# A change to a kernel

A Trainium2 kernel in raw Bass. Each change is traced through the code before it is run; then its result is given, and at the end why.

## The inputs

From the reference program:

~~~python
D_MODEL = 1024
BATCH = 1
SEQ = 256
DEPTH = 2
SSD_HEADS = 16
SSD_HEAD_DIM = 64
SSD_INNER = SSD_HEADS * SSD_HEAD_DIM
SSD_GROUPS = 2
SSD_STATE = 128
SSD_CONV = 4
SSD_CHUNK = 128
SSD_CONV_CH = SSD_INNER + 2 * SSD_GROUPS * SSD_STATE
DT_MIN = 1e-3
DT_MAX = 1e-1
SGU_WIDTH = 1024
SGU_GROUPS = 8
SGU_GROUP_DIM = SGU_WIDTH // SGU_GROUPS
SGU_CHUNK = 128
MLA_HEADS = 16
MLA_Q_RANK = 256
MLA_KV_RANK = 128
MLA_NOPE = 64
MLA_ROPE = 32
MLA_V = 64
MLA_QK = MLA_NOPE + MLA_ROPE
MLA_WIDTH = MLA_HEADS * MLA_V
ATTN_BLOCK = 128
ROPE_BASE = 10000.0
N_BRANCH = 3
IN_SSD = 2 * SSD_INNER + 2 * SSD_GROUPS * SSD_STATE + SSD_HEADS
IN_SGU = 2 * SGU_WIDTH
IN_MLA = MLA_Q_RANK + MLA_KV_RANK + MLA_ROPE
IN_GATE = N_BRANCH * D_MODEL
N_IN = IN_SSD + IN_SGU + IN_MLA + IN_GATE
FFN_DENSE = 2816
N_EXPERTS = 8
TOP_K = 2
FFN_EXPERT = 3584
N_DENSE = (DEPTH + 1) // 2
N_MOE = DEPTH // 2
EPS = 1e-6
LN_EPS = 1e-5
kernel_name = 'hybrid_ssd_sgu_mla_moe_block'
~~~

The reference program's inputs, by name, type and shape:

~~~text
x: float32 [1, 256, 1024]
mix_norm_g: float32 [2, 1024]
w_in: float32 [2, 1024, 8112]
conv_w: float32 [2, 4, 1536]
conv_b: float32 [2, 1536]
dt_bias: float32 [2, 16]
a_log: float32 [2, 16]
d_skip: float32 [2, 16]
ssd_norm_g: float32 [2, 1024]
sgu_ln_g: float32 [2, 1024]
sgu_ln_b: float32 [2, 1024]
sgu_w: float32 [2, 8, 128, 128]
sgu_b: float32 [2, 8, 128]
q_norm_g: float32 [2, 256]
w_uq: float32 [2, 256, 1536]
kv_norm_g: float32 [2, 128]
w_ukv: float32 [2, 128, 2048]
q_head_g: float32 [2, 96]
k_head_g: float32 [2, 96]
w_br_ssd: float32 [2, 1024, 1024]
w_br_sgu: float32 [2, 1024, 1024]
w_br_mla: float32 [2, 1024, 1024]
w_out: float32 [2, 1024, 1024]
ffn_norm_g: float32 [2, 1024]
ffn_w_gate: float32 [1, 1024, 2816]
ffn_w_up: float32 [1, 1024, 2816]
ffn_w_down: float32 [1, 2816, 1024]
router_w: float32 [1, 1024, 8]
moe_w_gate: float32 [1, 8, 1024, 3584]
moe_w_up: float32 [1, 8, 1024, 3584]
moe_w_down: float32 [1, 8, 3584, 1024]
~~~

## The kernel

This version passes the check below. Parts that the changes do not touch are left out, as marked.

~~~python
from contextlib import ExitStack
import concourse.bass as bass
from concourse import mybir
ALU = mybir.AluOpType
ACT = mybir.ActivationFunctionType
F32 = mybir.dt.float32
I32 = mybir.dt.int32
F32R = mybir.dt.float32r
AX = mybir.AxisListType
P = 128
NT = 2
D = 1024
KD = D // P
# ... lines 14 to 24 left out
N = 512
SLOT = KD * N
# ... lines 27 to 32 left out
LAT = 416
# ... lines 34 to 48 left out
def mixer_panels():
    out = [(f"xbc{n}", "in", C_XBC + N * n, N) for n in range(3)]
    out += [("lat", "in", C_LAT, LAT_DT)]
    out += [("u0", "in", C_U, N)]
    out += [("uq", "uq", 0, HEADS * QK), ("ukv", "ukv", 0, HEADS * 2 * HD)]
# ... lines 54 to 56 left out
    for b, br in enumerate(("ssd", "sgu", "mla")):
# ... lines 58 to 61 left out
    return out
def psum_jobs():
    j = ["vec"] + [f"ht{t}{h}" for t in range(NT) for h in range(2)]
# ... lines 65 to 72 stand in the diff
    j += ["v10", "v11", "yd10", "yd11"] + [f"z{n}{t}" for n in range(2) for t in range(NT)]
    j += ["wt0", "wt1", "lng0", "lng1", "lnb0", "lnb1"]
    j += closing("ssd")
# ... lines 76 to 79 left out
    for kind, i in attention_order():
        if kind != "quarter":
            j += [f"{kind}{i}"]
        elif i[1] == 3:
# ... lines 84 to 93 left out
        for panel, first in CLAIMED_BEFORE.items():
# ... lines 95 to 99 left out
def place_banks():
    bank, turn = {}, 0
# ... lines 102 to 106 left out
        elif name in TURN_BANKS:
# ... lines 108 to 140 left out
def quarters_before():
# ... lines 142 to 148 left out
    assert not waiting
    return out
PANELS = mixer_panels()
JOBS = psum_jobs()
JOB = {name: i for i, name in enumerate(JOBS)}
assert len(JOB) == len(JOBS)
SPREAD = ("gate_sgu0", "gate_sgu1", "br_sgu0", "br_sgu1", "gate_mla0")
# ... lines 156 to 159 left out
assert sorted(CLAIMS) == sorted(JOBS)
# ... lines 161 to 164 left out
BANK_USE = {name: sum(BANK[n] == BANK[name] for n in CLAIMS[:i]) for i, name in enumerate(CLAIMS)}
RING = 3
MOE_RING = 7
DENSE_PANELS = [(c, min(N, FFN_DENSE - c)) for c in range(0, FFN_DENSE, N)]
MOE_PANELS = [(c, N) for c in range(0, FFN_EXPERT, N)]
LAYER_USES = len(PANELS) + 3 * len(DENSE_PANELS)
LAYER_FILLS = [len(range(s, LAYER_USES, RING)) for s in range(RING)]
assert 3 * len(MOE_PANELS) % MOE_RING == 0
ITEM_USES = 3 * len(MOE_PANELS) // MOE_RING
MIXER_HI_SLOTS = 4
# ... lines 175 to 184 stand in the diff
    for job in JOBS:
        name, last = job[:-1], job[-1]
        if job.startswith("xbc"):
            n = int(last)
# ... lines 189 to 195 stand in the diff
        order += [(use_of[p], r) for p, r in now]
# ... lines 197 to 203 stand in the diff
def pieces_used():
# ... lines 205 to 214 stand in the diff
            used[c] = ("job", name + "1")
    return used
USED = pieces_used()
class Split:
    def __init__(self, widths):
# ... lines 220 to 225 left out
        self.at = {x: u for u, x in enumerate(self.order)}
        self.pieces = []
        self.first = []
        for u, (kind, i) in enumerate(self.order):
# ... lines 230 to 237 left out
MOE = Split([w for _, w in MOE_PANELS])
# ... lines 239 to 241 left out
assert len(MOE.pieces) % HI_SLOTS == 0 and EARLY <= MOE.first[1]
SCATTER_BANKS = (6, 7, 1, 3)
MOE_SLOTS = (4, 5, 6, 2, 0, 1, 3)
SLOT_FREE_AFTER = {4: "yT_mla11", 5: "yT_mla11", 6: "br_mla11", 3: "out11"}
EACH_LAYER = {
# ... lines 247 to 253 stand in the diff
    "mixer_hi_made": len(MIXER_PIECES), "mixer_lo_made": len(MIXER_PIECES),
    "mixer_piece_used": sum(what == "piece" for what, _ in USED.values())}
DENSE_ADDS = {"panel_done": len(DENSE.order), "piece_used": len(DENSE.pieces) - len(DENSE.order),
# ... lines 257 to 260 left out
class Chain:
    def __init__(self, eng, sem):
        self.eng, self.sem, self.n = eng, sem, 0
# ... lines 264 to 266 left out
    def sync(self):
        self.eng.wait_ge(self.sem, self.n)
# ... lines 269 to 271 left out
def hybrid_trunk(nc, A, out):
    with ExitStack() as ctx:
# ... lines 274 to 294 left out
        arena_base = nc.sbuf_base - 4 * free
# ... lines 296 to 305 left out
        slots = [piece(s * SLOT, SLOT)[0] for s in range(MOE_RING)]
        at = RING * SLOT
# ... lines 308 to 310 left out
        kT, _ = piece(at, HEADS, NT * P)
        xin, at = piece(at, 2, 2, NT * P + TAPS - 1)
        xc, at = piece(at, CONV_CHUNKS, NT * P)
        qT, _ = piece(at, HEADS, NT * P)
        xh, at = piece(at, NT, D)
        tmp, _ = piece(at_conv + KD * NT * P, HEADS * QK)
        key_sq, _ = piece(at_conv + KD * NT * P, NT * HEADS * NOPE)
        xs, at = piece(at, NT, D)
        o, _ = piece(at, NT, D)
        q, at = piece(at, NT, HEADS * QK)
        at += 48
        at_k = at
        k, at = piece(at, NT, HEADS * QK)
        v, at = piece(at, NT, HEADS, HD)
        prob, _ = piece(at, 2, N)
# ... lines 326 to 331 stand in the diff
        vs, at = piece(at, NT, D)
        sgu_raw, _ = piece(at, 8, P)
# ... lines 334 to 339 stand in the diff
        prev, _ = piece(at, 2, N)
        xd, _ = piece(at + 2 * N, D)
        merged, at = piece(at, NT, D)
        at_mixer_hi = at
        assert at + MIXER_HI_SLOTS * D <= free
        at = MOE_RING * SLOT
        fn, at = piece(at, NT, D)
        at_sg = at
        sg, at = piece(at, NT, N)
        at_h = at
        h, at = piece(at, NT, N)
        at_xg = at
        xg, at = piece(at, KD, P)
        at_y = at
        at += D
        pick, at = piece(at, NT, P)
        wpick, at = piece(at, NT, P)
        at_place = at
        at += NT * P
        items, at = piece(at, 8, ITEM_SLOTS * EXPERTS)
        pos_item, at = piece(at, NT, ITEM_SLOTS)
        route, at = piece(at, 12, NT, EXPERTS)
        def over(name, base, at, shape):
            return nc.alloc_sbuf_tensor_at(name, [P] + shape, F32R, offset=base + 4 * at)
        w_lo = [over(f"w_lo{s}", arena_base, s * SLOT, [SLOT]) for s in range(MOE_RING)]
        w_item = items[:, 7, 0:NT * (ITEM_SLOTS + 1)].rearrange("p (t i) -> p t i", t=NT)
        at += NT * ITEM_SLOTS
        y_hi = over("y_hi", arena_base, at_y, [D])
        y_lo = [over("y_lo0", arena_base, at_sg + N, [N]), over("y_lo1", arena_base, at_h + N, [N])]
        place_T = over("place_T", arena_base, at_place, [NT, P])
# ... lines 370 to 375 stand in the diff
        yT_hi = over("yT_hi", arena_base, at_k, [KD, NT * P])
        hid_hi = over("hid_hi", arena_base, at, [NT, N])
        hid_lo = over("hid_lo", arena_base, at + NT * N, [NT, N])
        at += 2 * NT * N
        xg_hi = over("xg_hi", arena_base, at, [KD, P])
        at += KD * P
        w_hi = over("w_hi", arena_base, at, [HI_SLOTS, D])
        assert at + HI_SLOTS * D <= free
        s_at = [0]
        def tiny(n):
            s_at[0] += n
            assert s_at[0] <= 512
# ... lines 388 to 425 left out
        before = cst("before", P)
# ... lines 427 to 449 left out
        ring_full = [sem(f"ring_full{s}") for s in range(MOE_RING)]
# ... lines 451 to 457 left out
        bank_full = local("bank_full")
        bank_free = [local(f"bank_free{b}") for b in range(8)]
        dve_steps = local("dve_steps")
        small_in = local("small_in")
        dt_in = local("dt_in")
        S = {name: local(name) for name in (
# ... lines 464 to 470 stand in the diff
            "mixer_hi_made", "mixer_lo_made", "mixer_piece_used", "h_hi_made", "h_lo_made",
            "yT_hi_made", "yT_lo_made", "hi_made", "lo_made", "piece_used", "panel_done", "hT_hi_made", "hT_lo_made",
            "first_tile_made", "mean_inverted", "second_normed", "picked", "w_picked", "y_hi_made", "gathered", "xg_made", "xg_hi_made", "xg_lo_made", "wpickT_full", "wpickT_made",
            "y_copied", "scattered", "added", "dt_exp",
            "logits", "chosen", "ranks", "gap_made", "gap_exp")}
        assert numbers == list(range(numbers[0], numbers[0] + len(numbers)))
        cleared = range(numbers[0], numbers[-1] + 1)
        bank_uses = [sum(bank_of(name) == b for name in JOBS) for b in range(8)]
        splitters = {}
        layer = {}
        def passed(eng, name, n):
            L = layer[id(eng)]
            eng.wait_ge(S[name], L * EACH_LAYER[name] + n)
        def job_done(eng, name):
            L = layer[id(eng)]
# ... lines 486 to 493 stand in the diff
            if c >= MIXER_HI_SLOTS:
                what, n = USED[c - MIXER_HI_SLOTS]
                if what == "job":
# ... lines 497 to 511 stand in the diff
            job_done(eng, name)
            return ps[:, bank_of(name)]
        def give(name, ins):
            ins.then_inc(bank_free[bank_of(name)], 1)
        def given(eng, name):
            keep_ahead(eng, name)
            b = bank_of(name)
            L = layer[id(eng)]
            eng.wait_ge(bank_free[b], L * bank_uses[b] + BANK_USE[name] + 1)
        def wait_panel(eng, split, kind, i, past, before):
            eng.wait_ge(S["panel_done"], before["panel_done"] + past * len(split.order) + split.at[(kind, i)] + 1)
        def split_pieces(eng, split, done_, upto, slot_of, one_piece, wait_full):
# ... lines 524 to 531 left out
        def hidden_free(eng, split, i, tiles, past, before):
            if i > 2 - tiles:
                wait_panel(eng, split, "down", i - (1 if tiles == 2 else 2), past, before)
# ... lines 535 to 538 left out
        def hi_free(eng, split, c, past, before):
            c += past * len(split.pieces)
            if c >= HI_SLOTS:
# ... lines 542 to 544 left out
                if last:
                    eng.wait_ge(S["panel_done"], before["panel_done"] + u + 1)
                else:
                    eng.wait_ge(S["piece_used"], before["piece_used"] + c - HI_SLOTS + 1 - u)
        def halves(name):
            return sorted(((t, hh) for t in range(NT) for hh in range(2)), key=lambda x: JOB[f"{name}{x[0]}{x[1]}"])
        def begin(eng, turn):
            eng.wait_ge(go, turn)
            eng.sem_inc(begun, 1)
# ... lines 554 to 567 left out
        def _(sp):
# ... lines 569 to 571 left out
            for L in range(DEPTH):
                one = slice(L, L + 1)
                def panel(use):
                    name, src, c, width = PANELS[use]
                    s, n = use % RING, use // RING
                    kc = chunks_of.get(src, KD)
                    sp.wait_ge(ring_used[s], L * LAYER_FILLS[s] + n + 1)
                    dst = slot_view(s, kc, width)
                    if name == "lat":
                        with nc.allow_non_contiguous_dma(reason="sixteen columns of each row"):
                            sp.dma_start(dst[:, :, LAT:], W["in"][one, :, :, C_DT:C_DT + HEADS].rearrange(
                                "a p k n -> p (a k) n")).then_inc(dt_in, 16)
                        dst, width = dst[:, :, 0:LAT], LAT
                    sp.dma_start(dst, W[src][one, :, :, c:c + width].rearrange("a p k n -> p (a k) n")
                                 ).then_inc(ring_full[s], 16)
# ... lines 587 to 609 left out
                if L < 1:
                    for u, (kind, i) in enumerate(DENSE.order):
                        c, width = DENSE_PANELS[i]
# ... lines 613 to 621 left out
                        sp.dma_start(dst, w).then_inc(ring_full[s], 16)
            moe_w = {kind: A[f"moe_w_{kind}"][0].rearrange("e (k p) n -> e p k n", p=P) for kind in ("gate", "up", "down")}
            def moe_panel(u, expert):
                kind, p = MOE.order[u]
                c, width = MOE_PANELS[p]
# ... lines 627 to 633 left out
                sp.dma_start(dst, w.rearrange("a p k n -> p (a k) n")).then_inc(ring_full[s], 16)
            for e in range(EXPERTS):
                for u in range(len(MOE.order)):
                    s, n = moe_slot(u), u // MOE_RING
                    if e == 0 and n == 0 and s in SLOT_FREE_AFTER:
                        sp.wait_ge(bank_full, (DEPTH - 1) * len(JOBS) + JOB[SLOT_FREE_AFTER[s]] + 1)
# ... lines 640 to 679 left out
        def _(pe):
# ... lines 681 to 683 left out
            def bank(name):
                n, b = BANK_USE[name], bank_of(name)
                claimed.append(name)
                if n:
                    pe.wait_ge(bank_free[b], layer[id(pe)] * bank_uses[b] + n)
                return ps[:, b]
# ... lines 690 to 692 left out
            def done(ins):
                claimed.remove(JOBS[turn[0]])
                turn[0] += 1
                ins.then_inc(bank_full, 1)
            def release():
                while unreleased:
                    s, signal, n = unreleased.pop(0)
                    pe.wait_ge(signal, n)
                    pe.sem_inc(ring_used[s], 1)
# ... lines 702 to 714 left out
            def ffn(split, tiles, slot_of, lhs, acc, before, before_turn=None, before_down=None, past=0, in_first=None,
# ... lines 716 to 725 left out
                for c, (u, at_, n, ends) in enumerate(split.pieces):
                    kind, i = split.order[u]
                    s, width = slot_of(u), split.widths[i]
# ... lines 729 to 736 left out
                    hi, lo = w_hi[:, c % HI_SLOTS, 0:n], w_lo[s][:, at_:at_ + n]
                    for t in range(tiles):
                        if kind == "down":
                            j = at_ // D
                            a_hi, a_lo = (a[:, hidden_in(i, tiles), :][:, t, j * P:(j + 1) * P] for a in (hid_hi, hid_lo))
# ... lines 742 to 749 left out
                        else:
                            b = ps[:, (0 if kind == "gate" else 2) + t, 0:width]
                            for j in range(n // width):
                                kk = at_ // width + j
                                a_hi, a_lo = lhs(kk, t)
# ... lines 755 to 758 left out
                    last.then_inc(S["panel_done" if ends else "piece_used"], 1)
# ... lines 760 to 779 left out
            for L in range(DEPTH):
                layer[id(pe)] = L
                turn[0] = 0
                use = [0]
                def panel(name):
                    assert PANELS[use[0]][0] == name, (PANELS[use[0]], name)
# ... lines 786 to 793 stand in the diff
                    c = piece_no[0]
                    piece_no[0] += 1
                    passed(pe, "mixer_lo_made", c + 1)
                    return mixer_piece(c)[2:]
                def project(name, lhs, upto=4, between=None):
                    s, _, width = panel(name)
                    banks = [bank(f"{name}{t}") for t in range(NT)]
                    def quarters(first, end):
                        for r in range(first, end):
                            hi, lo = split_piece()
                            for t in range(NT):
                                b = banks[t][:, 0:width]
                                for j in range(2):
                                    kk = 2 * r + j
                                    a_hi, a_lo = lhs(kk, t)
                                    pe.matmul(b, a_hi, hi[:, j, :], start=(kk == 0), stop=False)
# ... lines 810 to 858 left out
                for n in range(3):
                    s, _, _ = panel(f"xbc{n}")
                    for i in range(2):
                        b = bank(f"xbc{2 * n + i}")
                        for j in range(2):
                            hi, lo = split_piece()
# ... lines 865 to 884 left out
                done(last)
                for t in range(NT):
                    passed(pe, "lat_normed", t + 1)
                    turn_over(f"latT{t}", [lat[:, t, c * P:(c + 1) * P] for c in range(3)])
# ... lines 889 to 893 left out
                b = bank("cb")
                for c in range(NT):
                    for g in range(2):
                        at = (2 * c + g) * P
# ... lines 898 to 921 stand in the diff
                given(pe, "bt")
                for g in range(2):
                    done(pe.matmul(bank(f"st{g}")[:], b_tok[:, g, :], xd[:, g * N:(g + 1) * N], start=True, stop=True))
                for g in range(2):
                    given(pe, f"st{g}")
                    done(pe.matmul(bank(f"yo{g}")[:], xc[:, 10 + g, P:2 * P], prev[:, g, :], start=True, stop=True))
                for c in range(NT):
                    for qd in range(4):
                        b = bank(f"rb{c}{qd}")
# ... lines 931 to 934 left out
                        done(last)
# ... lines 936 to 1124 left out
        def _(act):
            def copy_out(name, out_ap, in_ap):
                give(name, act.activation(out_ap, in_ap, ACT.Copy))
            def lead(hi, s, at_, n):
                act.activation(hi, slots[s][:, at_:at_ + n], ACT.Copy).then_inc(S["hi_made"], 1)
# ... lines 1130 to 1159 left out
            for L in range(DEPTH):
                layer[id(act)] = L
                leads = [0]
                def lead_mixer(upto):
                    while leads[0] < min(upto, len(MIXER_PIECES)):
                        c = leads[0]
                        leads[0] += 1
                        s, value, hi, _ = mixer_piece(c)
                        use, r = MIXER_PIECES[c]
                        if r == 0:
                            act.wait_ge(ring_full[s], L * (16 * LAYER_FILLS[s]) + 16 * (use // RING + 1))
# ... lines 1171 to 1173 left out
                        act.activation(hi, value, ACT.Copy).then_inc(S["mixer_hi_made"], 1)
# ... lines 1175 to 1183 left out
                act.activation(xn[:, 1, :], x[:, 1, :], ACT.Copy, scale=rs[:, 1:2]).then_inc(S["second_normed"], 1)
# ... lines 1185 to 1187 left out
                for t in range(NT):
                    for hh in range(2):
                        given(act, f"ht{t}{hh}")
                        cut = (slice(None), slice(4 * hh, 4 * hh + 4), slice(t * P, (t + 1) * P))
                        act.activation(hT_hi[cut], hT[cut], ACT.Copy).then_inc(S["h_hi_made"], 1)
# ... lines 1193 to 1213 left out
                lead_mixer(NEEDED["u00"])
                for t in range(NT):
                    given(act, f"lat{t}")
                    act.activation(vs[:, t, 0:256], lat[:, t, 0:256], ACT.Square, accum_out=ssl[:, t, 0:1])
                    act.activation(vs[:, t, 256:384], lat[:, t, 256:384], ACT.Square, accum_out=ssl[:, t, 1:2]
                                   ).then_inc(S["latsq_made"], 1)
                passed(act, "latmean_made", 1)
                act.activation(rsl, ssl, ACT.Sqrt).then_inc(S["latroot_made"], 1)
                def gelu_u(n):
                    for t in range(NT):
# ... lines 1224 to 1229 stand in the diff
                act.activation(decay, decay, ACT.Exp).then_inc(S["cs_exp"], 1)
                for t in range(NT):
# ... lines 1232 to 1246 stand in the diff
                        copy_out(f"kv{t}{n}", v[:, t, 4 * n:4 * n + 4, :], b[:, :, NOPE:])
                gelu_u(1)
                for g in range(2):
# ... lines 1250 to 1262 left out
                for t in range(NT):
                    act.activation(by(key_sq, h=NOPE)[:, t * HEADS:(t + 1) * HEADS, :], by(k[:, t, :], h=QK)[:, :, 0:NOPE],
                                   ACT.Square).then_inc(S["hsq_made"], 1)
# ... lines 1266 to 1283 left out
                for t in range(NT):
                    for g in range(2):
                        cut = xh[:, t, g * N:(g + 1) * N]
# ... lines 1287 to 1299 left out
                for t in range(NT):
                    for hh in range(2):
                        given(act, f"yT_ssd{t}{hh}")
                        cut = (slice(None), slice(4 * hh, 4 * hh + 4), slice(t * P, (t + 1) * P))
                        act.activation(ssd_hi[cut], yT[cut], ACT.Copy).then_inc(S["yT_hi_made"], 1)
# ... lines 1305 to 1353 left out
                if L < 1:
                    def dense_full(u):
                        act.wait_ge(ring_full[dense_slot(u)], 16 * ((len(PANELS) + u) // RING + 1))
                    def split_half(hh):
                        for t in range(NT):
                            given(act, f"ft{t}{hh}")
                            cut = (slice(None), slice(4 * hh, 4 * hh + 4), slice(t * P, (t + 1) * P))
                            act.activation(hT_hi[cut], hT[cut], ACT.Copy).then_inc(S["hT_hi_made"], 1)
# ... lines 1362 to 1379 left out
            def lead_early(past, before):
                for c in range(EARLY):
                    panel, at_, n, _ = MOE.pieces[c]
# ... lines 1383 to 1388 left out
            act.wait_ge(ring_full[first], 16 * (uses0[first] + 1))
# ... lines 1390 to 1399 left out
            for t in range(NT):
                act.activation(fn[:, t, :], x[:, t, :], ACT.Copy, scale=frs[:, t:t + 1]).then_inc(S["fn_made"], 1)
            def lead_tokens(made):
                act.wait_ge(S["xg_made"], made)
                act.activation(xg_hi[:], xg, ACT.Copy).then_inc(S["xg_hi_made"], 1)
            def place(turned, scattered):
# ... lines 1406 to 1408 left out
                act.activation(place_T[:], by(ps[:, 3, 0:NT * P], h=P), ACT.Copy).then_inc(S["wpickT_made"], 1)
# ... lines 1410 to 1419 left out
            for e in range(STRAIGHT):
                def moe_full(u):
                    s = moe_slot(u)
                    act.wait_ge(ring_full[s], 16 * (e * ITEM_USES + uses0[s] + u // MOE_RING + 1))
# ... lines 1424 to 1432 left out
                act.wait_ge(ring_full[first], 16 * ((e + 1) * ITEM_USES + uses0[first] + 1))
# ... lines 1434 to 1439 left out
            with act.Fori(STRAIGHT, n_items) as item:
                begin(act, item)
                def more_full(u):
                    s = moe_slot(u)
                    act.wait_ge(ring_full[s], item * (16 * ITEM_USES) + 16 * (uses0[s] + u // MOE_RING + 1))
# ... lines 1445 to 1449 left out
                with act.If(item < n_items - 1):
                    act.wait_ge(ring_full[first], item * (16 * ITEM_USES) + 16 * (uses0[first] + 1 + ITEM_USES))
# ... lines 1452 to 1458 left out
        def _(dve):
# ... lines 1460 to 1469 left out
            def ffn(split, tiles, slot_of, before, after=None, tokens=None, early=0, past=0, scale=None, first_ahead=AHEAD):
# ... lines 1471 to 1476 left out
                for i, width in enumerate(split.widths):
# ... lines 1478 to 1482 left out
                    if scale is None:
                        ins = dve.tensor_tensor(h[:, 0:tiles, 0:width], ps[:, 2:2 + tiles, 0:width], sg[:, 0:tiles, 0:width],
                                                ALU.mult)
                    else:
                        for t in range(tiles):
                            ins = dve.scalar_tensor_tensor(h[:, t, 0:width], ps[:, 2 + t, 0:width], scale[:, t:t + 1],
# ... lines 1489 to 1495 left out
                    dve.tensor_tensor(hid_lo[:, hidden_in(i, tiles), 0:width], ps[:, 2:2 + tiles, 0:width],
                                      hid_hi[:, hidden_in(i, tiles), 0:width].bitcast(F32), ALU.subtract).then_inc(S["hid_made"], 1)
# ... lines 1498 to 1505 left out
            for L in range(DEPTH):
                layer[id(dve)] = L
                rests = [0]
                def rest_mixer(upto):
                    while rests[0] < min(upto, len(MIXER_PIECES)):
                        c = rests[0]
                        rests[0] += 1
                        _, value, hi, lo = mixer_piece(c)
                        passed(dve, "mixer_hi_made", c + 1)
                        dve.tensor_tensor(lo, value, hi.bitcast(F32), ALU.subtract).then_inc(S["mixer_lo_made"], 1)
# ... lines 1516 to 1533 left out
                for t in range(NT):
                    for hh in range(2):
                        cut = (slice(None), slice(4 * hh, 4 * hh + 4), slice(t * P, (t + 1) * P))
# ... lines 1537 to 1541 left out
                for i in range(6):
                    given(dve, f"xbc{i}")
                    for tap in range(TAPS):
                        for j in range(2):
# ... lines 1546 to 1550 left out
                            else:
                                ins = dve.scalar_tensor_tensor(xc[:, c, :], src, w, xc[:, c, :], ALU.mult, ALU.add)
# ... lines 1553 to 1574 left out
                for t in range(NT):
                    mark(dve.tensor_scalar(lat[:, t, 0:256], lat[:, t, 0:256], rsl[:, t, 0:1], None, ALU.mult))
                    dve.tensor_scalar(lat[:, t, 256:384], lat[:, t, 256:384], rsl[:, t, 1:2], None, ALU.mult
                                      ).then_inc(S["lat_normed"], 1)
                def turn_key():
# ... lines 1580 to 1589 left out
                    for j, (m, n) in enumerate(((x1, cos), (x2, sin), (x1, sin), (x2, cos))):
# ... lines 1591 to 1593 left out
                    mark(dve.tensor_tensor(key_pe[:, 1, :, halves_[0]], r[0], r[1], ALU.subtract))
# ... lines 1595 to 1601 left out
                for t in range(NT):
                    b = take(dve, f"latT{t}")
                    give(f"latT{t}", dve.tensor_tensor(latT[:, :, t * P:(t + 1) * P], by(b[:, 0:3 * P], h=P),
# ... lines 1605 to 1610 stand in the diff
                                      ).then_inc(S["xs_made"], 1)
                b = take(dve, "bt")
                give("bt", dve.tensor_copy(b_tok, by(b[:, 0:2 * P], h=P)))
# ... lines 1614 to 1623 left out
                def turn_query(t):
                    passed(dve, "hsq_made", t + 1)
# ... lines 1626 to 1628 left out
                    r = tmp[:, 0:4 * HEADS * HALF_ROPE].rearrange("p (a h c) -> p a h c", a=4, h=HEADS)
                    for j, m in enumerate((x1, x2, x1, x2)):
                        mark(dve.tensor_tensor(r[:, j], m, repeat(turning[:, j, t, :], HEADS), ALU.mult))
# ... lines 1632 to 1639 stand in the diff
                    b = take(dve, f"yo{g}")
                    give(f"yo{g}", dve.tensor_tensor(by(xd[:, g * N:(g + 1) * N], h=HD), by(b, h=HD),
                                                     spread(expcs[:, 8 * g:8 * g + 8], HD), ALU.mult))
                for g in range(2):
                    given(dve, f"yo{g}")
                    cut = xh[:, 1, g * N:(g + 1) * N]
                    mark(dve.tensor_tensor(cut, cut, xd[:, g * N:(g + 1) * N], ALU.add))
                given(dve, "cb")
                for c in range(NT):
# ... lines 1649 to 1665 left out
                    for g in range(2):
                        cut = xh[:, c, g * N:(g + 1) * N]
# ... lines 1668 to 1671 left out
                for t in range(NT):
# ... lines 1673 to 1676 left out
                    else:
                        ins.then_inc(S["hmean_made"], 1)
                for n in range(2):
                    for t in range(NT):
                        cut = xh[:, t, n * N:(n + 1) * N]
                        given(dve, f"yd{t}{n}")
                        given(dve, f"z{n}{t}")
                        dve.tensor_tensor(cut, cut, gate[:, t, :], ALU.mult).then_inc(S["y_made"], 1)
# ... lines 1685 to 1706 left out
                for what, op in (("lng", ALU.mult), ("lnb", ALU.add)):
                    rest_mixer(NEEDED["gate_ssd01"])
                    for hh in range(2):
                        b = take(dve, f"{what}{hh}")
                        for t in range(NT):
                            if what == "lnb":
                                given(dve, f"lng{hh}")
                            cut = vs[:, t, hh * N:(hh + 1) * N]
                            ins = dve.tensor_tensor(cut, b, cut, op)
# ... lines 1716 to 1728 left out
                for t in range(NT):
                    for hh in range(2):
                        cut = (slice(None), slice(4 * hh, 4 * hh + 4), slice(t * P, (t + 1) * P))
# ... lines 1732 to 1735 left out
                def turned(name, dst_hi, dst_lo, pairs):
                    for t, hh in pairs:
                        cut = (slice(None), slice(4 * hh, 4 * hh + 4), slice(t * P, (t + 1) * P))
# ... lines 1739 to 1743 left out
                def merge(br, n, tiles=range(NT)):
                    for t in tiles:
                        b = take(dve, f"br_{br}{n}{t}")
                        given(dve, f"gate_{br}{n}{t}")
                        cut = merged[:, t, n * N:(n + 1) * N]
                        if br == "ssd":
                            give(f"br_{br}{n}{t}", dve.tensor_tensor(cut, b, gate[:, t, :], ALU.mult))
                            given(dve, f"br_{br}{n}{t}")
                            dve.tensor_copy(small[:, 509:510], small[:, 510:511]).then_inc(S["gated"], 1)
                        else:
                            give(f"br_{br}{n}{t}", dve.tensor_tensor(gate[:, t, :], b, gate[:, t, :], ALU.mult))
                            given(dve, f"br_{br}{n}{t}")
                            dve.tensor_tensor(cut, cut, gate[:, t, :], ALU.add).then_inc(S["gated"], 1)
                def turn_keys():
# ... lines 1758 to 1764 left out
                    for t in range(NT):
                        ins = dve.tensor_tensor(by(k[:, t, :], h=QK)[:, :, NOPE:], repeat(key_pe[:, 1, t, :], HEADS),
# ... lines 1767 to 1775 left out
                for t in range(NT):
                    for n in range(2):
                        given(dve, f"u{n}{t}")
                    for hh in range(2):
                        b = take(dve, f"mx{t}{hh}")
                        for i in range(4):
                            g = 4 * hh + i
                            cut = u[:, t, g * P:(g + 1) * P]
                            ins = dve.scalar_tensor_tensor(cut, b[:, i * P:(i + 1) * P], col("sgu_b", g), cut,
# ... lines 1785 to 1830 left out
                def add_out(n):
                    for t in range(NT):
                        b = take(dve, f"out{n}{t}")
                        cut = x[:, t, n * N:(n + 1) * N]
# ... lines 1835 to 1840 left out
                def split_half(hh):
                    for t in range(NT):
                        cut = (slice(None), slice(4 * hh, 4 * hh + 4), slice(t * P, (t + 1) * P))
# ... lines 1844 to 1850 left out
                if L < 1:
# ... lines 1852 to 1868 left out
                    for t in range(NT):
                        if t:
                            dve.wait_ge(S["panel_done"], len(DENSE.order))
                        for half in range(2):
                            cut = x[:, t, half * N:(half + 1) * N]
                            dve.tensor_tensor(cut, ps[:, 4 + 2 * t + half], cut, ALU.add).then_inc(x_made, 1)
# ... lines 1875 to 1931 left out
            def rest_of_tokens(hi_made):
                dve.wait_ge(S["xg_hi_made"], hi_made)
                dve.tensor_tensor(xg_lo[:], xg, xg_hi[:].bitcast(F32), ALU.subtract).then_inc(S["xg_lo_made"], 1)
# ... lines 1935 to 1939 left out
            def add_outputs(signal, scattered, weight, halves_signal=(1,)):
                for j in range(4):
                    half, t = j // 2, j % 2
                    dve.wait_ge(S["scattered"], scattered + j + 1)
                    cut = x[:, t, half * N:(half + 1) * N]
                    ins = dve.scalar_tensor_tensor(cut, ps[:, SCATTER_BANKS[j]], weight[t], cut, ALU.mult, ALU.add)
# ... lines 1946 to 2077 left out
~~~

## The check

Each version is built for the chip and then run in the instruction-level simulator with its race detector on. The run must end, and the outputs must be finite and agree with the reference within bounds. A version can fail by a data race, a semaphore race, a deadlock, NaN or inf, wrong values, a read of memory that it has not written, or a refusal by the build. The simulator fills memory that was never written with NaN and refuses most reads of bytes that still belong to an earlier tile. The race detector takes semaphore waits and drains, with what follows from them, as order. Queue order serves between TensorE's matmuls and transposes, except in the row-tile case below; on another engine it does not order a compute instruction's write after an earlier compute instruction's read, whatever the distance. It also counts as data races, when nothing orders them, two engines on one PSUM bank and 32-partition quadrant, reads included; two matmuls from different row tiles of one tiling mode into one bank and quadrant; and two Pool instructions in which different Q7 cores both read or both write the same 16 partitions, the cores being counted from each operand's start partition. A wait on an engine's compute instruction covers its earlier compute instructions. Most reads of SBUF or PSUM bytes last written under another tensor's name are refused, padding included.

## Change 1, to the kernel above

~~~diff
--- before.py
+++ after.py
@@ -65,8 +65,8 @@
     j += [f"xbc{i}" for i in range(6)] + ["lat0", "lat1"]
     j += ["u00", "u01"]
     j += ["cs", "latT0", "latT1"] + [f"xt{t}{h}" for t in range(NT) for h in range(2)] + ["bt", "cb"]
-    j += [f"q{t}{n}" for t in range(NT) for n in range(3)]
-    j += [f"kv{t}{n}" for t in range(NT) for n in range(4)]
+    j += [f"q{t}{n}" for n in range(3) for t in range(NT)]
+    j += [f"kv{t}{n}" for n in range(4) for t in range(NT)]
     j += ["u10", "u11"]
     j += ["st0", "st1", "yo0", "yo1"] + [f"rb0{q}" for q in range(4)]
     j += ["v00", "v01", "yd00", "yd01"] + [f"rb1{q}" for q in range(4)]
@@ -175,10 +175,12 @@
 MIXER_AHEAD = 3
 HI_SLOTS = 6
 AHEAD = 4
-WHOLE = ("uq", "ukv")
+LATENT = {"uq": 3, "ukv": 2}
 EARLY_PIECES = {"mT00": (("br_mla1", 0), ("br_mla1", 1)), "br_mla10": (("br_mla1", 2), ("br_mla1", 3)),
                 "mT01": (("out0", 0), ("out0", 1)), "out00": (("out1", 0), ("out1", 1), ("out0", 2), ("out0", 3)),
                 "ft00": (("out1", 2),), "out10": (("out1", 3),), **BEFORE}
+LATENT_PIECES = {**{f"q0{r}": ("uq", r) for r in range(3)}, **{f"kv0{2 * r}": ("ukv", r) for r in range(2)}}
+LATENT_USED = {**{("uq", r): f"q1{r}" for r in range(3)}, **{("ukv", r): f"kv1{2 * r + 1}" for r in range(2)}}
 def piece_order():
     order, before_job = [], {}
     use_of = {p[0]: use for use, p in enumerate(PANELS)}
@@ -189,7 +191,9 @@
             now = [(f"xbc{n // 2}", 2 * (n % 2)), (f"xbc{n // 2}", 2 * (n % 2) + 1)]
         elif job in EARLY_PIECES:
             now = EARLY_PIECES[job]
-        elif last == "0" and name in use_of and name not in WHOLE + SPREAD:
+        elif job in LATENT_PIECES:
+            now = [LATENT_PIECES[job]]
+        elif last == "0" and name in use_of and name not in SPREAD:
             now = [(name, r) for r in range(4)]
         else:
             now = []
@@ -197,7 +201,7 @@
         before_job[job] = len(order)
     return order, before_job
 MIXER_PIECES, NEEDED = piece_order()
-assert len(MIXER_PIECES) == len(set(MIXER_PIECES)) == 4 * (len(PANELS) - len(WHOLE))
+assert len(MIXER_PIECES) == len(set(MIXER_PIECES)) == 4 * (len(PANELS) - len(LATENT)) + sum(LATENT.values())
 def quarter_end(s):
     panel, r = QUARTERS[s]
     return MIXER_PIECES.index(([p[0] for p in PANELS].index(panel), r)) + 1
@@ -205,10 +209,12 @@
     used, counted = {}, 0
     for c, (use, r) in enumerate(MIXER_PIECES):
         name = PANELS[use][0]
-        ends = name.startswith("xbc") and r % 2 or r == 3
+        ends = name in LATENT or name.startswith("xbc") and r % 2 or r == 3
         counted += not ends
         if not ends:
             used[c] = ("piece", counted)
+        elif name in LATENT:
+            used[c] = ("job", LATENT_USED[(name, r)])
         elif name.startswith("xbc"):
             used[c] = ("job", f"xbc{2 * int(name[3:]) + r // 2}")
         else:
@@ -247,7 +253,7 @@
     "squared": 2, "mean_made": 1, "rooted": 1, "normed": 1, "mean_inverted": 1, "second_normed": 1, "conv_made": 6, "silu_made": 6, "dt_neg": 1, "dt_log": 1,
     "a_exp": 1, "adt_made": 1, "tail_made": 1, "cs_exp": 2, "xs_made": 2, "xd_made": 1, "decay_made": 8, "mt_made": 8,
     "y_made": 4, "ysq_made": 4, "ymean_made": 1, "yroot_made": 1, "y_normed": 2, "y_scale_made": 1, "latsq_made": 2,
-    "latmean_made": 1, "latroot_made": 1, "lat_normed": 2, "kv_copied": 8, "gated": 12, "hsq_made": 4, "hmean_made": 1,
+    "latmean_made": 1, "latroot_made": 1, "latT_hi_made": 1, "latT_lo_made": 1, "lat_normed": 2, "kv_copied": 8, "gated": 12, "hsq_made": 4, "hmean_made": 1,
     "hroot_made": 1, "hnorm_made": 3, "max_made": 12, "prob_made": 12, "o_made": 12, "var_made": 1, "vroot_made": 1,
     "v_normed": 2, "fsquared": 2, "fmean_made": 1, "frooted": 1, "frs_made": 1, "h_hi_made": 4, "h_lo_made": 4,
     "yT_hi_made": 16, "yT_lo_made": 4, "dt_exp": 1,
@@ -326,6 +332,7 @@
         probT, _ = piece(at + 2 * N, 2, N)
         lat, _ = piece(at, NT, LAT_DT)
         sgu_wT, _ = piece(at, 8, P)
+        at_latT_hi = at + 7 * P
         mt, at = piece(at, 4, N)
         xn, _ = piece(at, NT, D)
         u, at = piece(at, NT, D)
@@ -334,6 +341,7 @@
         cbm, _ = piece(at + 8 * P, 4, P)
         at_yT = at
         yT, at = piece(at, KD, NT * P)
+        at_latT = at
         latT, _ = piece(at, 3, NT * P)
         b_tok, _ = piece(at + 3 * NT * P, 2, P)
         gate, at = piece(at, NT, N)
@@ -370,6 +378,8 @@
         xg_lo = over("xg_lo", arena_base, at_xg, [KD, P])
         hT_lo = over("hT_lo", hT_base, 0, [KD, NT * P])
         hT_hi = over("hT_hi", arena_base, at_hT_hi, [KD, NT * P])
+        latT_hi = over("latT_hi", arena_base, at_latT_hi, [3, NT * P])
+        latT_lo = over("latT_lo", arena_base, at_latT, [3, NT * P])
         mixer_hi = over("mixer_hi", arena_base, at_mixer_hi, [MIXER_HI_SLOTS, D])
         yT_lo = over("yT_lo", arena_base, at_yT, [KD, NT * P])
         ssd_hi = over("ssd_hi", arena_base, at_conv, [KD, NT * P])
@@ -464,7 +474,7 @@
             "squared", "mean_made", "rooted", "normed", "conv_made", "silu_made", "dt_neg", "dt_log", "a_exp",
             "adt_made", "tail_made", "cs_exp", "xs_made", "xd_made", "decay_made", "mt_made", "y_made", "ysq_made",
             "ymean_made", "yroot_made", "y_normed", "y_scale_made",
-            "latsq_made", "latmean_made", "latroot_made", "lat_normed",
+            "latsq_made", "latmean_made", "latroot_made", "lat_normed", "latT_hi_made", "latT_lo_made",
             "kv_copied", "gated", "hsq_made", "hmean_made", "hroot_made", "hnorm_made", "max_made",
             "prob_made", "o_made", "var_made", "vroot_made", "v_normed", "fsquared", "fmean_made",
             "frooted", "frs_made", "fn_made", "sg_made", "h_made", "t_full", "hid_hi_made", "hid_made",
@@ -486,8 +496,7 @@
             eng.wait_ge(bank_full, L * len(JOBS) + JOB[name] + 1)
         def keep_ahead(eng, name):
             if id(eng) in splitters and JOB[name] >= JOB["xbc0"]:
-                splitters[id(eng)](NEEDED[name] + (MIXER_AHEAD if NEEDED[name] != NEEDED["q00"] or JOB[name] > JOB["q00"]
-                                                   else 0))
+                splitters[id(eng)](NEEDED[name] + MIXER_AHEAD)
         def norm_pieces(step):
             return min(NEEDED["yT_ssd11"] + step + 4, NEEDED["br_ssd11"] + MIXER_AHEAD)
         def piece_free(eng, c):
@@ -497,15 +506,23 @@
                     job_done(eng, n)
                 else:
                     passed(eng, "mixer_piece_used", n)
+        def mixer_hi_slot(c):
+            return (c - len(MIXER_PIECES)) % MIXER_HI_SLOTS
         def mixer_piece(c):
             use, r = MIXER_PIECES[c]
             name, src, _, width = PANELS[use]
             sl = use % RING
+            if name in LATENT:
+                kc, n = (2, N) if name == "uq" else (1, 2 * N)
+                def part(ap):
+                    return ap[:, 0:kc * width].rearrange("p (k n) -> p k n", k=kc)[:, :, r * n:(r + 1) * n]
+                hi = mixer_hi[:, mixer_hi_slot(c), :].rearrange("p (k n) -> p k n", k=kc)
+                return sl, part(slots[sl]), hi, part(w_lo[sl])
             def cut(ap):
                 ap = ap[:, 0:KD * width].rearrange("p (k n) -> p k n", k=KD)
                 return ap[:, :, r * P:(r + 1) * P] if name.startswith("xbc") else ap[:, 2 * r:2 * r + 2, :]
             kc, n = (KD, P) if name.startswith("xbc") else (2, width)
-            hi = mixer_hi[:, c % MIXER_HI_SLOTS, 0:kc * n].rearrange("p (k n) -> p k n", k=kc)
+            hi = mixer_hi[:, mixer_hi_slot(c), 0:kc * n].rearrange("p (k n) -> p k n", k=kc)
             return sl, cut(slots[sl]), hi, cut(w_lo[sl])
         def take(eng, name):
             keep_ahead(eng, name)
@@ -786,8 +803,6 @@
                     s, n = use[0] % RING, use[0] // RING
                     src, width = PANELS[use[0]][1], PANELS[use[0]][3]
                     use[0] += 1
-                    if name in WHOLE:
-                        pe.wait_ge(ring_full[s], L * (16 * LAYER_FILLS[s]) + 16 * (n + 1))
                     return s, slot_view(s, chunks_of.get(src, KD), width), width
                 piece_no = [0]
                 def split_piece():
@@ -898,24 +913,30 @@
                         last = pe.matmul(b[:, at:at + P], xc[:, 8 + g, c * P:(c + 1) * P],
                                          xc[:, 10 + g, c * P:(c + 1) * P], start=True, stop=True)
                 done(last)
-                s, w, _ = panel("uq")
-                for t in range(NT):
-                    given(pe, f"latT{t}")
-                    for n in range(3):
-                        b = bank(f"q{t}{n}")
-                        for kk in range(2):
-                            last = pe.matmul(b[:], latT[:, kk, t * P:(t + 1) * P], w[:, kk, n * N:(n + 1) * N],
-                                             start=(kk == 0), stop=(kk == 1))
-                        done(last)
-                        release()
+                def up_project(name, chunks, hi, lo):
+                    b = bank(name)
+                    t = int(name[-2])
+                    for j, kk in enumerate(chunks):
+                        a_hi, a_lo = (a[:, kk, t * P:(t + 1) * P] for a in (latT_hi, latT_lo))
+                        pe.matmul(b[:], a_hi, hi[:, j], start=(j == 0), stop=False)
+                        pe.matmul(b[:], a_hi, lo[:, j], start=False, stop=False)
+                        last = pe.matmul(b[:], a_lo, hi[:, j], start=False, stop=(kk == chunks[-1]))
+                    done(last)
+                    release()
+                s, _, _ = panel("uq")
+                passed(pe, "latT_lo_made", 1)
+                for n in range(3):
+                    hi, lo = split_piece()
+                    for t in range(NT):
+                        up_project(f"q{t}{n}", (0, 1), hi, lo)
                 unreleased.append((s, bank_full, L * len(JOBS) + turn[0]))
-                s, w, _ = panel("ukv")
-                for t in range(NT):
-                    for n in range(4):
-                        b = bank(f"kv{t}{n}")
-                        done(pe.matmul(b[:], latT[:, 2, t * P:(t + 1) * P], w[:, 0, n * N:(n + 1) * N],
-                                       start=True, stop=True))
-                        release()
+                s, _, _ = panel("ukv")
+                for n in range(4):
+                    if n % 2 == 0:
+                        hi, lo = split_piece()
+                    cut = slice(n % 2 * N, (n % 2 + 1) * N)
+                    for t in range(NT):
+                        up_project(f"kv{t}{n}", (2,), hi[:, :, cut], lo[:, :, cut])
                 unreleased.append((s, bank_full, L * len(JOBS) + turn[0]))
                 project("u1", hsplit)
                 passed(pe, "xd_made", 1)
@@ -1224,6 +1245,9 @@
                         b = take(act, f"u{n}{t}")
                         give(f"u{n}{t}", act.activation(u[:, t, n * N:(n + 1) * N], b, ACT.Gelu))
                 gelu_u(0)
+                given(act, "latT0")
+                given(act, "latT1")
+                act.activation(latT_hi[:], latT, ACT.Copy).then_inc(S["latT_hi_made"], 1)
                 given(act, "cs")
                 act.activation(expcs, csv[:, 1, :], ACT.Exp).then_inc(S["cs_exp"], 1)
                 passed(act, "tail_made", 1)
@@ -1232,15 +1256,16 @@
                     for hh in range(2):
                         b = take(act, f"xt{t}{hh}")
                         copy_out(f"xt{t}{hh}", xh[:, t, hh * N:(hh + 1) * N], b)
-                for t in range(NT):
-                    for n in range(3):
+                for n in range(3):
+                    for t in range(NT):
                         b = take(act, f"q{t}{n}")
                         copy_out(f"q{t}{n}", q[:, t, n * N:(n + 1) * N], b)
+                for t in range(NT):
                     for n in range(3):
                         given(act, f"q{t}{n}")
                     act.activation(squares[t], q[:, t, :], ACT.Square).then_inc(S["hsq_made"], 1)
-                for t in range(NT):
-                    for n in range(4):
+                for n in range(4):
+                    for t in range(NT):
                         b = by(take(act, f"kv{t}{n}"), h=2 * HD)
                         act.activation(by(k[:, t, :], h=QK)[:, 4 * n:4 * n + 4, 0:NOPE], b[:, :, 0:NOPE], ACT.Copy
                                        ).then_inc(S["kv_copied"], 1)
@@ -1605,6 +1630,10 @@
                                                        spread(col("q", 0, 3), P), ALU.mult))
                 dve.tensor_tensor(decay, csv[:, 2, :], csv[:, 0, :], ALU.subtract).then_inc(S["tail_made"], 1)
                 for t in range(NT):
+                    given(dve, f"latT{t}")
+                passed(dve, "latT_hi_made", 1)
+                dve.tensor_tensor(latT_lo[:], latT, latT_hi[:].bitcast(F32), ALU.subtract).then_inc(S["latT_lo_made"], 1)
+                for t in range(NT):
                     given(dve, f"xt{t}0")
                     given(dve, f"xt{t}1")
                     dve.tensor_tensor(by(xs[:, t, :], h=HD), by(xh[:, t, :], h=HD), spread(dtr[:, t, :], HD), ALU.mult
@@ -1632,8 +1661,9 @@
                     sync()
                     mark(dve.tensor_tensor(x1, r[:, 0], r[:, 1], ALU.subtract))
                     dve.tensor_tensor(x2, r[:, 2], r[:, 3], ALU.add).then_inc(S["hnorm_made"], 1)
+                rest_mixer(NEEDED["kv02"])
                 turn_query(0)
-                rest_mixer(NEEDED["q00"] + MIXER_AHEAD)
+                rest_mixer(NEEDED["kv02"] + 2)
                 turn_query(1)
                 link(dve.tensor_scalar(q_scale, q_scale, 1.0 / QK, EPS, ALU.mult, ALU.add))
                 for g in range(2):
~~~

### Trace

1. Hunks in order.
 - `psum_jobs`: `q{t}{n}` and `kv{t}{n}` become n-outer, t-inner.
 - `LATENT`, `LATENT_PIECES`, `LATENT_USED` and `piece_order`: uq becomes 3 pieces and ukv 2.
 - The length assert and `pieces_used`: end-of-use signals for those pieces.
 - `EACH_LAYER` and `S`: new `latT_hi_made` and `latT_lo_made`.
 - `latT_hi` is placed 7*P floats into the `lat`/`mt` region; `latT_lo` lies over `latT`.
 - `keep_ahead`: the exception is dropped.
 - `mixer_hi_slot`: slots are counted from the end; `mixer_piece` gains a latent form.
 - PE: the `ring_full` wait for whole panels goes; `up_project` issues three matmuls per chunk.
 - ACT: makes `latT_hi`; q and kv copies are reordered.
 - DVE: makes `latT_lo`; the rest_mixer targets around `turn_query` change.

2. Piece list. With a the count through u0 r3, uq0..uq2 are a..a+2, ukv0 and ukv1 are a+3 and a+4, and u1 starts at a+5. Jobs q00, q01, q02, kv00 and kv02 add one piece each. The job names match: `f"kv0{2 * r}"` gives kv00 and kv02. The assert counts 4*(panels-2)+5, which agrees. PE calls `split_piece` in that order: once per n for uq, and at n=0 and 2 for ukv.

3. Shapes. uq: width 1536, kc=2, n=512; hi is 2*512=1024=D, one slot. `part` views 3072 floats as [2,1536], within SLOT=4096, and takes columns 512r. ukv: width 2048, kc=1, n=1024; again one slot. `hi[:, j]` is [128,512] for q, and after `cut` for kv too. Each matmul fills one bank of 512 fp32, as the Trainium skill allows. `int(name[-2])` yields t for both q10 and kv13. For q, start is only at j=0 and stop only on the last product of chunk 1; for kv the one chunk starts and stops its own group. These close.

4. Do the reused hi slots wait for the right job? uq r is last read by q1r, ukv0 by kv11, ukv1 by kv13; `LATENT_USED` names exactly these. Latent pieces have `ends` true, so they do not count in `mixer_piece_used`, and `up_project` does not increment it. Consistent.

5. Slot rotation. The old total was a multiple of 4; the new one is 1 mod 4. `(c - len(MIXER_PIECES)) % 4` puts c=0 at slot 3, c=1 at 0, and the last piece at 3, as before, so the tail keeps its old overlay against `w_hi`. Distance 4 still means the same slot, which matches `USED[c - MIXER_HI_SLOTS]`. The first four pieces of layer 1 have no `piece_free` wait, but they follow layer 0's dense FFN through `x`. The start lines of the lead are left out.

6. `w_lo` of the latent panels. `w_lo[s]` is over `slots[s]`, so DVE replaces value by value-hi in place. ACT waits `ring_full` at r==0, DVE waits `mixer_hi_made`, and PE waits `mixer_lo_made`. This chain carries the removed PE `ring_full` wait. The parts are column-disjoint, so uq1 stays intact while uq0 is replaced. Release of slot 2 waits for `bank_full` after q12, and slot 0 after kv13.

7. Can dropping the exception deadlock? At u00, ACT leads to a+2, which needs u0 r2 used; PE needs only rests through a-1 for that, and rests are made in order. uq lives in ring slot 2, previously xbc2, so it does not wait for u0's release. At take(q00), target a+4 includes ukv0: its slot wants u0 r3, job u01, already past; its ring slot 0 wants lat's release, which the first `up_project` reaches at the latest through `release()`. For q00 PE needs nothing from ACT beyond what ACT issues before take(q00): earlier bank frees, `latT_hi` and the hi of uq0. Closed.

8. take(q01) leads to a+4, needing job q10, past by PE order. take(q02) leads u1 r0, needing q11 and u0's release, made by the first `up_project` at the latest. take(kv00) leads a+6, needing q12. kv02 leads a+7, needing kv11. take(u10) leads a+11, needing a+7 used, which needs only DVE's rest of a+7; DVE makes it at the yo0 take at the latest.

9. DVE side. At latT the rests run to a+2, enough for all six q jobs. `rest_mixer(NEEDED["kv02"])` runs to a+4 before `turn_query(0)`; its hi comes at ACT's take(q01). Does it hold up `hsq_made`? No: ACT needs only the q jobs. The next target is a+7; hi a+6 comes at take(kv00), after both query squares, and does not need `turn_query(0)`. So kv and the first half of u1 proceed. No cycle.

10. New latent signals. ACT: given latT0 and latT1, reads `latT`, writes `latT_hi`. DVE's latT products and its `tail_made` subtraction precede its wait for `latT_hi_made`; ACT's later wait for `tail_made` is therefore met. DVE then writes `latT_lo` over the bytes ACT has finished reading. PE's wait on `latT_lo_made` covers hi transitively. Every byte of both [3,256] operands is written first, under the names PE reads.

11. Does `latT_hi` collide? `lat` is 2*432=864 floats; `latT_hi` occupies 896 to 1664, inside `mt`'s 2048. `sgu_wT` ends at 1024, so it overlaps, as do `mt`, `prob` and `probT`. The mask work follows yo or rb, and the sgu transposes and attention follow those. Writers taking such jobs have waited `bank_full` beyond kv13, hence after PE's last read. The earlier layer's readers precede the new latT by the x chain. Where `squares` lies is left out, so its overlap cannot be tested. Gate over `latT_lo` is written at z jobs, past kv13.

12. Consumption order. ACT takes q and kv in PE's order, so shared banks drain in turn. Squares run after all q copies, with each tile's three `given` waits kept. `kv_copied` at value 4 no longer means tile 0. Is any reader waiting at 4? The key squares run over both tiles with no wait printed inside the loop, so a wait ahead must already cover both, namely 8. Other consumers are left out. Waits on kv{t}3 still cover that tile, since ACT is in order and kv03 follows kv00 to kv02.

13. Semaphores: one increment per layer for each new name, matching `EACH_LAYER`; `passed` uses L*1+1. Single writers, so no semaphore race appears. The split product drops only lo*lo, so values come out near fp32.

14. Weighing: no fault follows from the printed lines. The riskiest new access is PE reading `latT_hi` in the `mt` bytes through kv13, closed by later writers waiting on jobs past kv13; the residue is the unseen `squares` and `kv_copied` waits. The forecast is a pass.

Verdict before the run: it passes the check (chance of passing: 82 in 100).

### Result

The version passed the check. It also gave the right result on a Trainium2 chip.

## Why change 1 passed

A near version failed with a data race:

~~~text
RaceCondition: Single-core race (core 0)
WRITE(w_hi_117) without proper synchronization with prior op READ(mixer_hi_110) which is PE instruction #1774, but this WRITE is only synchronized with PE instructions through #1765.
Prior Instruction I-3030 :  PE Matmult out=[dt.float32@ps_set+2560:[[4096, 128], [1, 512]]] in=[dt.float32r@mixer_hi_110_set:[[4096, 128], [1, 512]], dt.float32r@hT_lo_106_set+1664:[[2048, 128], [1, 128]]] start_tensor_calc=False stop_tensor_calc=False tile_size=(128, 128) tile_position=(0, 0) 
[cut]
~~~

From that version to this one:

~~~diff
--- before.py
+++ after.py
@@ -507,4 +507,6 @@
                 else:
                     passed(eng, "mixer_piece_used", n)
+        def mixer_hi_slot(c):
+            return (c - len(MIXER_PIECES)) % MIXER_HI_SLOTS
         def mixer_piece(c):
             use, r = MIXER_PIECES[c]
@@ -515,5 +517,5 @@
                 def part(ap):
                     return ap[:, 0:kc * width].rearrange("p (k n) -> p k n", k=kc)[:, :, r * n:(r + 1) * n]
-                hi = mixer_hi[:, c % MIXER_HI_SLOTS, :].rearrange("p (k n) -> p k n", k=kc)
+                hi = mixer_hi[:, mixer_hi_slot(c), :].rearrange("p (k n) -> p k n", k=kc)
                 return sl, part(slots[sl]), hi, part(w_lo[sl])
             def cut(ap):
@@ -521,5 +523,5 @@
                 return ap[:, :, r * P:(r + 1) * P] if name.startswith("xbc") else ap[:, 2 * r:2 * r + 2, :]
             kc, n = (KD, P) if name.startswith("xbc") else (2, width)
-            hi = mixer_hi[:, c % MIXER_HI_SLOTS, 0:kc * n].rearrange("p (k n) -> p k n", k=kc)
+            hi = mixer_hi[:, mixer_hi_slot(c), 0:kc * n].rearrange("p (k n) -> p k n", k=kc)
             return sl, cut(slots[sl]), hi, cut(w_lo[sl])
         def take(eng, name):
~~~

The change makes the piece total 4*(panels - 2) + 5, so it leaves remainder 1 modulo `MIXER_HI_SLOTS` = 4, where the old total was a multiple of 4. With `c % MIXER_HI_SLOTS`, the last piece would move from slot 3 to slot 0. `return (c - len(MIXER_PIECES)) % MIXER_HI_SLOTS` counts from the end: the last piece stays in slot 3 and the fourth from last in slot 0. Pieces four apart still share a slot, so `piece_free` is unaffected.

The near version kept `c % MIXER_HI_SLOTS`. Its message names a read of `mixer_hi` at offset 0, which is slot 0, with `hT_lo` at +1664 = 6*256 + 128, so kk=6, t=1, a quarter-3 piece, in bank 2560/512 = 5. That is likely the last piece, `("out1", 3)`. A write of `w_hi` reached those bytes ordered only through PE #1765, while the read is #1774. `w_hi` overlays the mixer slots in the arena, and its first writes likely wait for an earlier job; those wait lines and the absolute offsets are left out.

The rule is the checker's, from the message: a write must be ordered after earlier reads of the same bytes. In the passing kernel the old multiple of 4 gave this protection by itself.

The trace in hindsight. Step 5 decided it: the total is "1 mod 4", c=0 goes to slot 3, c=1 to 0, the last piece to 3, and the tail "keeps its old overlay against `w_hi`". The near version's race confirms that this was the real risk, though step 14 ranked `latT_hi` in the `mt` bytes as riskiest. 

Left-out lines carried the layer-1 start in step 5, the later writers, `gate` and `squares` in step 11, and the `kv_copied` waits in step 12. The pass settles those doubts for the simulator run; the right result on the chip is a separate finding.

To carry over. When a change alters how many pieces rotate through a slot ring whose bytes a later buffer overlays, recount the total modulo the ring size and check which slot the last pieces occupy against the overlay's first waits.
